# A change to a kernel

A Trainium2 kernel in raw Bass. Each change is traced through the code before it is run; then its result is given, and at the end why.

## The inputs

From the reference program:

~~~python
D_MODEL = 1024
BATCH = 1
SEQ = 512
DEPTH = 2
N_MIXERS = 2
N_HYENA = (DEPTH + 1) // 2
N_RWKV = DEPTH // 2
RMS_EPS = 1e-6
HY_ORDER = 2
HY_N_PROJ = HY_ORDER + 1
HY_SHORT_CONV = 3
HY_EMB = 33
HY_BANDS = (HY_EMB - 1) // 2
HY_FILTER_WIDTH = 64
HY_DECAY_TARGET = 1e-2
HY_FAST_DECAY_PCT = 0.3
HY_SLOW_DECAY_PCT = 1.5
RW_HEAD = 64
RW_HEADS = D_MODEL // RW_HEAD
RW_DECAY_LORA = 64
RW_ICLR_LORA = 64
RW_VRES_LORA = 32
RW_GATE_LORA = 128
RW_GN_EPS = RW_HEAD * 1e-5
RW_N_LERP = 6
D_FF = ((8 * D_MODEL // 3 + 255) // 256) * 256
FFN_CONV = 3
_first_inputs = first_inputs
_narrow_inputs = first_inputs
DEPTH_2 = 1
MLA_HEADS = 4
QK_NOPE_DIM = 64
QK_ROPE_DIM = 32
V_HEAD_DIM = 64
Q_RANK = D_MODEL // 4
KV_RANK = D_MODEL // 8
ROPE_BASE = 10000.0
Q_BLOCK = 128
SG_GROUPS = 4
SG_WIDTH = D_MODEL // 4
SG_CHUNK = 128
CONV_WIDTH = D_MODEL // 4
CONV_K = 3
POOL_WINDOWS = (2, 4, 8, 16)
POOL_WIDTH = D_MODEL // 4
POOL_GROUP = POOL_WIDTH // 4
N_BRANCH = 4
EPS = 1e-6
N_MOD = 6
def setup_inputs(seed=0):
    out = dict(first_inputs(seed))
    for name, value in second_inputs(seed + 1).items():
        if name != "x":
            out[name + "_2"] = value
    for name, value in third_inputs(seed + 2).items():
        if name != "x":
            out[name + "_3"] = value
    return out
def setup_inputs(seed=0):
    import zlib
    import numpy as np
    out = dict(_drawn_inputs(seed))
    spreads = {}
    factors = {'gate_b_2': 3.44,
     'b_dw_3': 5.614,
     'g_conv_ln_3': 3.853,
     'b_conv_ln_3': 3.636,
     'g_out_attn_3': 3.644,
     'g_out_conv_3': 3.742,
     'g_norm2_3': 2.696}
    for name, (base, spread) in spreads.items():
        noise = np.random.default_rng([zlib.crc32(name.encode()), seed]).standard_normal(out[name].shape)
        drawn = base * np.exp(spread * noise) if base else spread * noise
        out[name] = jnp.asarray(drawn.astype(out[name].dtype))
    for name, factor in factors.items():
        out[name] = (out[name] * factor).astype(out[name].dtype)
    return out
~~~

## The kernel

This version passes the check below. Parts that the changes do not touch are left out, as marked.

~~~python
from contextlib import ExitStack, nullcontext
import numpy as np
import concourse.bass as bass
from concourse import mybir
F32 = mybir.dt.float32
F32R = mybir.dt.float32r
I32 = mybir.dt.int32
ACT = mybir.ActivationFunctionType
ALU = mybir.AluOpType
AX = mybir.AxisListType
P = 128
S = 512
D = 1024
DT = D // P
F1 = 2816
F1T = F1 // P
F2T = 4 * D // P
RING = 4
AHEAD = 3
SLAB = 1024
BANKS = 4
# ... lines 22 to 34 left out
AH = 8
# ... lines 36 to 81 left out
STAGE = {}
NSLAB = _tile = _shared = 0
for _name, _n, _s, _all in STREAM:
    STAGE[_name] = Stage(_name, _n, _s, _all, NSLAB, _tile, _shared)
# ... lines 86 to 91 left out
        STAGE[_name].split0, STAGE[_name].run_end = _split, STAGE[_run[-1]].slab0 + STAGE[_run[-1]].slabs
        _split += STAGE[_name].slabs
class Steps:
    def __init__(self, eng, sem):
        self.eng, self.sem, self.n = eng, sem, 0
    def go(self, ins):
        ins.then_inc(self.sem, 1)
        self.n += 1
    def carry(self):
        self.eng.sem_inc(self.sem, 1)
# ... lines 102 to 108 left out
    def tell(self, *sems):
        self.settle()
        for s in sems:
            self.eng.sem_inc(s, 1)
# ... lines 113 to 119 left out
        self.st, self.j, self.it, self.body = st, j, it, body
        self.idx = j if it is None else it * body + j
        self.bank = (st.tile0 + j) % BANKS
# ... lines 123 to 128 left out
def loop_tiles(eng, st, steps=None, body=8):
    full = st.tiles // body if st.per_tile and st.tiles >= 2 * body else 0
    peel = st.tiles - full * body if full else 0
    for j in range(peel):
        yield Tile(st, j, None, body)
    if full:
        if steps:
            steps.restart()
        with eng.Fori(0, full) as it:
            for j in range(peel, peel + body):
                yield Tile(st, j, it, body)
            if steps:
                steps.restart()
    else:
        for j in range(st.tiles):
            yield Tile(st, j, None, body)
def build(nc, d, out):
    ctx = ExitStack()
    with ctx:
        sems = {}
        def sem(name):
            if name not in sems:
                sems[name] = ctx.enter_context(nc.semaphore(name))
            return sems[name]
# ... lines 153 to 160 left out
        _, hyH_high = in_arena(("gap8", 40), ("hyena_high", DT))
        ffG_high, ffG_low, _, ffH = in_arena(("ffn1_high", F1T), ("ffn1_low", F1T), ("gap1", 4), ("ffn1_h", 2 * DT))
        _, f_high, f_low, fH = in_arena(("gap2", 16), ("ffn2_high", F2T // 2), ("ffn2_low", F2T // 2),
                                        ("ffn2_h", 2 * DT))
        _, mixB_high, mixA_low, mixB_low, _, mixA_high = in_arena(
            ("gap5", 24), ("mix_b_high", DT), ("mix_a_low", DT), ("mix_b_low", DT), ("gap6", DT), ("mix_a_high", DT))
        _, bH = in_arena(("gap3", 48), ("in2_h", 2 * DT))
        _, H3_high, _, H3_low = in_arena(("gap4", 21), ("in3_high", DT), ("gap7", 24), ("in3_low", DT))
        _, mask2, _, sel3, _, mask3 = in_arena(("gap9", 30), ("mask2", 1), ("gap10", 4), ("sel3", 3), ("gap11", 10), ("mask3", 1))
# ... lines 170 to 173 left out
        arena = sb("arena", [P, NT, S])
# ... lines 175 to 177 left out
        X = sb("X", [P, DT, S])
        with nc.sbuf_tensor("h_low", [P, DT, S], F32R) as h_low:
            pass
        H = sb("H", [P, DT, S])
        root = sb("root", [P, S])
        par = sb("par", [P, NPAR])
        cst = sb("cst", [P, NCST])
        gp = ctx.enter_context(nc.psum_tensor("gp", [P, BANKS, S], F32))
        aux = ctx.enter_context(nc.psum_tensor("aux", [P, BANKS, S], F32))
        def pcol(name, i=0):
            return par[:, bass.ds(POFF[name] + i, 1)]
# ... lines 189 to 195 left out
        drained = [sem(f"drained{i}") for i in range(BANKS)]
        x_ready = sem("x_ready")
# ... lines 198 to 201 left out
        sq_ready, sq_folded = sem("sq_ready"), sem("sq_folded")
# ... lines 203 to 209 left out
        def bank_wait(pe, t):
            if t.it is not None or t.st.tile0 + t.j >= BANKS:
                pe.wait_ge(drained[t.bank], t.bank_uses())
# ... lines 213 to 233 left out
        def split_first_act(act, name, lo=0, hi=AHEAD):
            st = STAGE[name]
            for s in range(lo, hi):
                split_act(act, st.slab0 + s, st)
        def split_ahead_act(act, t):
            st, per = t.st, t.st.per_tile
            for s in range(per):
                slab = st.slab0 + t.j * per + s
                if t.it is None and slab + AHEAD >= st.run_end:
                    continue
                split_act(act, slab + AHEAD, st, t.it, t.body * per)
        def split_stage_act(act, a, name, body=8):
# ... lines 246 to 261 left out
        def split_pe(pe, name, high, low, ksizes=None, before=None, body=8, beside=None, between=None, opening=0):
            st = STAGE[name]
            kt = ksizes or [DT] * st.per_tile
            def low_wait(t, s):
                j = t.j * st.per_tile + s
                pe.wait_ge(low_ready, st.split0 + j + 1 if t.it is None else
                           t.it * (t.body * st.per_tile) + (st.split0 + j + 1))
            def passes(t, s, i, k):
                if between:
                    between(t.j, k)
                slab, w = st.slab0 + t.j * st.per_tile + s, slice(i * P, (i + 1) * P)
                for q, (wt, x) in enumerate(((w_high, high), (w_high, low), (w_low, high))):
                    last = nc.tensor.matmul(gp[:, t.bank, :], wt[:, slab % RING, w], x(k), start=(k == 0 and q == 0),
                                            stop=(k == sum(kt) - 1 and q == 2))
                return last
            def opened(tiles):
                for k in range(DT):
                    before(k)
                    for t in tiles:
                        if k == 0:
                            bank_wait(pe, t)
                            low_wait(t, 0)
                        last = passes(t, 0, k, k)
                        if k == DT - 1:
                            last.then_inc(slab_done, 1)
            if opening:
                opened([Tile(st, j, None, body) for j in range(opening)])
            for t in loop_tiles(pe, st, None, body):
                if t.it is None and t.j < opening:
                    continue
                if beside:
                    beside(t.j)
                bank_wait(pe, t)
                k = 0
                for s, n in enumerate(kt):
                    low_wait(t, s)
                    for i in range(n):
                        if before and t.j == 0:
                            before(k)
                        last = passes(t, s, i, k)
                        k += 1
                    last.then_inc(slab_done, 1)
        def tiles_of(tensor, base=0):
            return lambda k: tensor[:, base + k, :]
        h_made, h_high = sem("dft_ready"), sem("spec_read")
        def high_act(act, a, high, shift=None, keep=False):
            for k in range(DT):
                n_act.h += 1
                act.wait_ge(h_made, n_act.h)
                bias = None if shift is None else pcol("b_ada3", shift * DT + k)
                if keep:
                    a(nc.scalar.activation(H[:, k, :], H[:, k, :], ACT.Identity, bias=bias))
                if bias is None or keep:
                    nc.scalar.activation(high(k), H[:, k, :], ACT.Copy).then_inc(h_high, 1)
                else:
                    nc.scalar.activation(high(k), H[:, k, :], ACT.Identity, bias=bias).then_inc(h_high, 1)
# ... lines 318 to 334 left out
        def split_norm_dve(dve, v, gain, parts, g0=0):
            n_dve.sums += 1
            n_dve.sq += DT
            dve.wait_ge(stat_ready, n_dve.sums)
            split_h_dve(dve, v, tiles_of(parts), tiles_of(parts, DT), lambda k: nc.vector.scalar_tensor_tensor(
                out=H[:, k, :], in0=X[:, k, :], scalar=pcol(gain, g0 + k), in1=root[:], op0=ALU.mult, op1=ALU.mult))
        def split_gain_act(k, gain, g0, high):
            nc.scalar.activation(high(k), X[:, k, :], ACT.Copy, scale=pcol(gain, g0 + k))
        def split_gain_dve(k, gain, g0, high, low):
            nc.vector.scalar_tensor_tensor(out=low(k), in0=X[:, k, :], scalar=pcol(gain, g0 + k),
                                           in1=high(k).bitcast(F32), op0=ALU.mult, op1=ALU.subtract).then_inc(h_ready, 1)
        def residual_gain_act(act, a, name, gain, g0, high, sq):
            base = n_act.x - DT
            def made(k):
                act.wait_ge(x_ready, base + k + 1)
                split_gain_act(k, gain, g0, high)
                nc.scalar.activation(sq(k), X[:, k, :], ACT.Square).then_inc(sq_ready, 1)
# ... lines 352 to 357 left out
        def residual_gain_dve(dve, v, name, bias, gain, g0, high, low, sq):
            def made(k):
                dve.wait_ge(sq_ready, n_dve.sq + k + 1)
                split_gain_dve(k, gain, g0, high, low)
                if k:
                    fold_dve(v, sq, k)
            for t in loop_tiles(dve, STAGE[name], v):
                consume_wait(dve, t)
# ... lines 366 to 369 left out
                v.tell(drained[t.bank], x_ready)
# ... lines 371 to 376 left out
        def inverse_root(act, a, scale, eps, bank=0, into=None):
# ... lines 378 to 380 left out
            act.wait_ge(sum_ready, n_act.sums)
# ... lines 382 to 385 left out
        def root_dve(dve, v):
            n_dve.sums += 1
            n_dve.sq += DT
            dve.wait_ge(stat_ready, n_dve.sums)
        def h_parts_before(pe):
            n_pe.h += DT
            base = n_pe.h - DT
            return lambda k: pe.wait_ge(h_ready, base + k + 1)
        def split_tile_dve(dve, v, src, high, low, done):
            v(nc.vector.tensor_copy(high, src))
            v.go(nc.vector.tensor_tensor(low, src, high, ALU.subtract))
            v.tell(done)
        def consume_wait(eng, t):
            st = t.st
            if st.per_tile:
                eng.wait_ge(slab_done, t.ready())
            elif t.j < st.tiles - 1:
                eng.wait_ge(shared_done, st.shared0 + t.j + 1)
            else:
                eng.wait_ge(slab_done, st.slab0 + st.slabs)
# ... lines 406 to 408 left out
        def at(base, t, per):
            return base + per * t.j if t.it is None else t.it * (per * t.body) + (base + per * t.j)
        def squares_beside_act(act, a, name, src, sq, src_wait):
            def square(k):
                src_wait(k)
                nc.scalar.activation(sq(k), src(k), ACT.Square).then_inc(sq_ready, 1)
# ... lines 415 to 419 left out
        def norm_act(act, a, n, src, sq, src_wait, scale, eps="eps", root_wait=None, first=None):
            for k in range(n):
# ... lines 422 to 424 left out
                nc.scalar.activation(sq(k), src(k), ACT.Square).then_inc(sq_ready, 1)
# ... lines 426 to 428 left out
        def norm_pe(pe, n, sq):
            if n_pe.sums:
                pe.wait_ge(stat_ready, n_pe.sums)
            for k in range(n):
                n_pe.sq += 1
                pe.wait_ge(sq_ready, n_pe.sq)
                last = nc.tensor.matmul(aux[:, 0, :], ones, sq(k), start=(k == 0), stop=(k == n - 1))
            last.then_inc(sum_ready, 1)
            n_pe.sums += 1
        def folded_norm_pe(pe, sq, apart=True):
            if n_pe.sums:
                pe.wait_ge(stat_ready, n_pe.sums)
            n_pe.folds += 1
            n_pe.sq += DT
            pe.wait_ge(sq_folded, n_pe.folds)
            if apart:
                nc.tensor.matmul(aux[:, 0, :], ones, sq(DT - 2), start=True, stop=False)
                pe.wait_ge(sq_ready, n_pe.sq)
            nc.tensor.matmul(aux[:, 0, :], ones, sq(DT - 1), start=not apart, stop=True).then_inc(sum_ready, 1)
            n_pe.sums += 1
        def constants_pe(n):
            for _ in range(n):
                nc.tensor.matmul(aux[:, 3, :], ones, cst[:, 0:S], start=True, stop=True)
        def fold_dve(v, sq, k):
            v(nc.vector.tensor_tensor(sq(k), sq(k), sq(k - 1), ALU.add))
        def folds_dve(dve, v, sq, n=DT - 1):
            for k in range(1, n):
                dve.wait_ge(sq_ready, n_dve.sq + k + 1)
# ... lines 457 to 465 left out
        n_pe, n_act, n_dve = Count(), Count(), Count()
        Xk, Hk = (lambda k: X[:, k, :]), (lambda k: H[:, k, :])
        def arena_tiles(base):
            return lambda k: arena[:, base + k, :]
        def x_wait(eng, count):
            base = count.x - DT
            def wait(k):
                if base >= 0:
                    eng.wait_ge(x_ready, base + k + 1)
# ... lines 475 to 477 left out
        def pre_norm_act(act, a, first=None):
            norm_act(act, a, DT, Xk, Hk, x_wait(act, n_act), 1.0 / D, first=first)
            n_act.x += DT
        def root_norm_act(act, a):
            norm_act(act, a, 0, None, None, None, 1.0 / D)
            n_act.x += DT
        def pre_norm_dve(dve, v, gain, g0=0):
            norm_dve(dve, v, DT, Xk, lambda k: pcol(gain, g0 + k), Hk, h_ready)
            n_dve.h += DT
        def h_before(pe):
            n_pe.h += DT
            need = n_pe.h
            def before(t):
# ... lines 491 to 493 left out
        def residual_dve(dve, v, name, bias=None, body=8, sq=None, beside=None):
            st = STAGE[name]
            for t in loop_tiles(dve, st, v, body):
                consume_wait(dve, t)
# ... lines 498 to 504 left out
                v.tell(drained[t.bank], x_ready)
# ... lines 506 to 510 left out
        def copy_act(act, a, name, dst, func=ACT.Copy, bias=None, rows=P, done=None, body=8):
            st = STAGE[name]
            for t in loop_tiles(act, st, a, body):
                if st.split0 is not None:
                    split_ahead_act(act, t)
                consume_wait(act, t)
                kw = {} if bias is None else {"bias": bias(t.idx)}
                a.go(nc.scalar.activation(dst(t.idx), gp[0:rows, t.bank, :], func, **kw))
                a.tell(*([drained[t.bank]] + ([done] if done else [])))
# ... lines 520 to 560 left out
        def hyena_pe(pe):
# ... lines 562 to 601 left out
            for j in range(2):
                slot = (st.slab0 + j) % RING
                slab_wait(pe, st.slab0 + j)
                for c in range(2):
# ... lines 606 to 608 left out
                    elif c:
                        for b in range(BANKS):
                            pe.wait_ge(drained[b], 24 // BANKS)
# ... lines 612 to 652 left out
            split_pe(pe, "hy_out", tiles_of(hyH_high), tiles_of(h_low),
                     before=lambda k: pe.wait_ge(hy_ready, k + 1))
        def hyena_act(act, a):
# ... lines 656 to 663 left out
            for k in range(DT):
                nc.scalar.activation(arena[:, hX1 + k, :], X[:, k, :], ACT.Square).then_inc(sq_ready, 1)
            n_act.x += DT
            split_first_act(act, "hy_in", 2)
            for t in loop_tiles(act, STAGE["hy_in"], a, body=24):
# ... lines 669 to 690 left out
                nc.scalar.activation(arena[:, hX1 + t.idx, :], z, ACT.Identity, scale=pcol("hy_conv_w", 24 + t.idx),
                                     bias=pcol("hy_conv_b", t.idx)).then_inc(hy_copied, 1)
# ... lines 693 to 726 left out
        def hyena_dve(dve, v):
# ... lines 728 to 759 left out
            for t in loop_tiles(dve, STAGE["hy_in"], v, body=24):
                consume_wait(dve, t)
# ... lines 762 to 776 left out
                v.tell(drained[t.bank])
# ... lines 778 to 805 left out
            for t in loop_tiles(dve, STAGE["hy_idft"]):
                consume_wait(dve, t)
# ... lines 808 to 816 left out
                v.tell(drained[t.bank], hy_scaled)
# ... lines 818 to 826 left out
        def ffn1_pe(pe, layer):
# ... lines 828 to 831 left out
            split_pe(pe, f"down{layer}", tiles_of(ffG_high), tiles_of(ffG_low), ksizes=[8, 8, 6],
                     before=lambda k: pe.wait_ge(pair_done, layer * F1T + 2 + k + 1))
# ... lines 834 to 873 left out
        def ffn1_act(act, a, layer):
            base = layer * F1T
# ... lines 876 to 879 left out
            for t in loop_tiles(act, STAGE[f"up{layer}"], a):
                tmp, z = arena[:, ffT + t.j % 4, :], gp[:, t.bank, :]
                split_ahead_act(act, t)
                if t.it is None and t.j == 0:
                    root_act(act, a)
                    if layer:
                        act.wait_ge(ada_c, 16)
                        act.wait_ge(stat_ready, n_act.sums)
# ... lines 888 to 891 left out
                act.wait_ge(pair_done, p + (base + 1))
                act.wait_ge(hy_scaled, scaled(layer, t))
                nc.scalar.activation(tmp, z, ACT.Identity, scale=ff_cols(layer, t, 1),
                                     bias=pcol("ff_conv_b", layer * 2 * F1T + t.idx)).then_inc(aff_ready, 1)
# ... lines 896 to 902 left out
            else:
                squares_beside_act(act, a, f"down{layer}", Xk, arena_tiles(ffX2), x_wait(act, n_act))
        def ffn1_dve(dve, v, layer):
            if layer == 0:
                dve.sem_inc(pair_done, 2)
            base = layer * F1T
# ... lines 909 to 919 left out
            for t in loop_tiles(dve, STAGE[f"up{layer}"], v):
                y, z = arena[:, ffT + t.j % 4, :], gp[:, t.bank, :]
                consume_wait(dve, t)
# ... lines 923 to 926 left out
                dve.wait_ge(aff_ready, at(2 * base + 1, t, 1))
# ... lines 928 to 931 left out
                if t.j % 2 == 0:
                    v.tell(drained[t.bank], gate_ready)
                else:
                    v.tell(drained[t.bank])
# ... lines 936 to 1033 left out
        def rwkv_pe(pe):
# ... lines 1035 to 1037 left out
            for n, (w, out, slabs) in enumerate(((side[0], tiles[0], 0), (MU_W, tiles[1], 1), (side[1], tiles[2], 1),
# ... lines 1039 to 1043 left out
                for k in range(DT):
                    if n == 0 and k == 2:
                        folded_norm_pe(pe, arena_tiles(ffX2))
                    if n == 0:
                        pe.wait_ge(x_ready, DT + k + 1)
                    last = nc.tensor.matmul(dst, w[:, k, :], X[:, k, :], start=(k == 0), stop=(k == DT - 1))
                last.then_inc(lora_psum, 1)
                if slabs:
                    pe.wait_ge(lora_psum, F3 + n + 1)
                    pe.sem_inc(slab_done, slabs)
# ... lines 1054 to 1073 left out
            for m in range(3):
                split_pe(pe, MIX_STAGE[m], *(tiles_of(x) for x in MIX_PARTS[m % 2]),
                         before=lambda k, m=m: pe.wait_ge(rw_xx, m * DT + k + 1), beside=key_norms if m == 2 else None)
# ... lines 1077 to 1094 left out
            for b in range(BANKS):
                pe.wait_ge(drained[b], (t0 - b + BANKS - 1) // BANKS)
# ... lines 1097 to 1121 left out
            def opening(it):
# ... lines 1123 to 1298 left out
            split_pe(pe, "rw_o", tiles_of(hyH_high), tiles_of(ffG_high), before=lambda k: pe.wait_ge(yg_ready, k + 1))
        def rwkv_act(act, a):
            root_norm_act(act, a)
            tiles = list(loop_tiles(act, STAGE["rw_lora1"]))
            def raw(n):
# ... lines 1304 to 1306 left out
                a.tell(*([drained[tiles[n].bank]] if n < 4 else []), lora_raw)
# ... lines 1308 to 1331 left out
            for t in loop_tiles(act, STAGE["rw_v"], a):
# ... lines 1333 to 1337 left out
                consume_wait(act, t)
                a.go(nc.scalar.activation(arena[:, wV + t.j, :], gp[:, t.bank, :], ACT.Copy))
                a.tell(drained[t.bank], rkv_ready)
# ... lines 1341 to 1406 left out
        def rwkv_pool(pool, g):
            cols = lambda name, at_, n: par[:, POFF[name] + at_:POFF[name] + at_ + DT].unsqueeze(2).broadcast_to((P, DT, n))
            gain = lambda n: cols("norm_mix", DT, n)
# ... lines 1410 to 1466 left out
        def rwkv_dve(dve, v):
# ... lines 1468 to 1656 left out
            def gate(t):
                consume_wait(dve, t)
# ... lines 1659 to 1665 left out
            def free(t):
                dve.wait_ge(yg_ready, t.j + 1)
                dve.sem_inc(drained[t.bank], 1)
# ... lines 1669 to 1682 left out
            before = []
            for t in loop_tiles(dve, STAGE["rw_g2"]):
# ... lines 1685 to 1689 left out
                if before:
                    low(before[-1])
                if len(before) > 1:
                    free(before[-2])
                before.append(t)
            low(before[-1])
            free(before[-2])
            free(before[-1])
            residual_gain_dve(dve, v, "rw_o", None, "norm_ffn", DT, tiles_of(ffH), tiles_of(ffH, DT),
# ... lines 1699 to 1707 left out
        def final_gain_act(act, a):
            base = n_act.x - DT
            def made(k):
                act.wait_ge(x_ready, base + k + 1)
                split_gain_act(k, "norm_mix_pre2", 0, tiles_of(bH))
                nc.scalar.activation(sq_x(k), X[:, k, :], ACT.Square).then_inc(sq_ready, 1)
                nc.scalar.activation(sq_g(k), X[:, k, :], ACT.Square, scale=pcol("final_norm", k)).then_inc(sq_ready, 1)
            n_act.x += DT
            for t in loop_tiles(act, STAGE["down1"], a):
                if t.j == 0:
                    act.wait_ge(final_scaled, PAST + 1)
                else:
                    made(t.j - 1)
                split_ahead_act(act, t)
            made(DT - 1)
        def final_gain_dve(dve, v, beside):
            def made(k):
                dve.wait_ge(sq_ready, n_dve.sq + 2 * k + 2)
                split_gain_dve(k, "norm_mix_pre2", 0, tiles_of(bH), tiles_of(bH, DT))
                if k:
                    v.go(nc.vector.tensor_tensor(sq_x(k), sq_x(k), sq_x(k - 1), ALU.add))
                    v(nc.vector.tensor_tensor(sq_g(k), sq_g(k), sq_g(k - 1), ALU.add))
            for t in loop_tiles(dve, STAGE["down1"], v):
                consume_wait(dve, t)
                x = X[:, t.j, :]
                v.go(nc.vector.tensor_tensor(x, gp[:, t.bank, :], x, ALU.add))
                v.tell(drained[t.bank], x_ready)
                if t.j:
                    made(t.j - 1)
                beside(t.j)
            made(DT - 1)
            v.tell(sq_folded)
# ... lines 1740 to 1742 left out
        def final_sums_pe(pe):
            n_pe.folds += 1
            n_pe.sq += 2 * DT
            pe.wait_ge(sq_folded, n_pe.folds)
            nc.tensor.matmul(aux[:, 0, :], ones, sq_x(DT - 1), start=True, stop=True)
            nc.tensor.matmul(aux[:, 1, :], ones, sq_g(DT - 1), start=True, stop=True).then_inc(final_sums, 1)
        def final_roots_act(act, a):
# ... lines 1750 to 1758 left out
            n_act.x += DT
# ... lines 1760 to 1767 left out
        def final_norm_dve(dve, v, lo, hi):
            for k in range(lo, hi):
                nc.vector.scalar_tensor_tensor(out=X[:, k, :], in0=X[:, k, :], scalar=pcol("final_norm", k), in1=ROOT_1,
                                               op0=ALU.mult, op1=ALU.mult).then_inc(x_ready, 1)
                n_dve.x += 1
        def in2_scale(dve, v, t):
            consume_wait(dve, t)
# ... lines 1775 to 1783 left out
        def mean_act(act, width):
            n_act.sums += 1
            act.wait_ge(sum_ready, n_act.sums)
            nc.scalar.activation(root[:], aux[:, 0, :], ACT.Copy, scale=1.0 / width).then_inc(stat_ready, 1)
        def centre_dve(dve, v, n, src):
            n_dve.sums += 1
            dve.wait_ge(stat_ready, n_dve.sums)
            for k in range(n):
                v.go(nc.vector.tensor_tensor(src(k), src(k), root[:], ALU.subtract))
            v.tell(ln_c)
        def scale_shift_dve(dve, v, n, src, gain, bias, dst, done):
# ... lines 1795 to 1797 left out
            for k in range(n):
                v(nc.vector.scalar_tensor_tensor(out=dst(k), in0=src(k), scalar=gain(k), in1=root[:],
# ... lines 1800 to 1803 left out
        class Unit:
            def __init__(self, q, k, mask, nk, v, out, root=None, chosen=0):
                self.q, self.k, self.mask, self.nk, self.v, self.out = q, k, mask, nk, v, out
                self.root, self.chosen = root, chosen
# ... lines 1808 to 1848 left out
        def stat(n, i):
            return root[:, 4 * (n % 2) + i:4 * (n % 2) + i + 1]
        def attention_act(act, A, beside=None):
# ... lines 1852 to 1857 left out
            def exp(i):
# ... lines 1859 to 1862 left out
                nc.scalar.activation(A.p(n)[:, 0:u.nk], gp[:, n % A.banks, 0:u.nk], ACT.Exp, bias=stat(n, 1),
                                     scale=A.scale if u.root is None else u.root,
# ... lines 1865 to 1872 left out
        def attention_dve(dve, v, A, beside=None):
            def maximum(i):
                u, n = A.units[i], A.u0 + i
                dve.wait_ge(at_score, n + 1)
                v(nc.vector.tensor_reduce(stat(n, 0), gp[:, n % A.banks, 0:u.nk], AX.X, ALU.max))
                if u.root is None:
                    nc.vector.tensor_scalar(stat(n, 1), stat(n, 0), -A.scale, None, ALU.mult).then_inc(at_max, 1)
                else:
                    nc.vector.tensor_scalar(stat(n, 1), stat(n, 0), u.root, -1.0, ALU.mult, ALU.mult).then_inc(at_max, 1)
# ... lines 1882 to 1887 left out
                p = A.p(n)[:, 0:u.nk]
                nc.vector.tensor_scalar(p, p, stat(n, 3), None, ALU.mult).then_inc(at_norm, 1)
                if i + 2 < len(A.units):
                    maximum(i + 2)
                if beside:
                    beside(i)
# ... lines 1894 to 1912 stand in the diff
                split_ahead_act(act, t)
                consume_wait(act, t)
                act.wait_ge(f_ready, at(base + 1, t, 1))
                a.go(nc.scalar.activation(arena[:, fT + t.j % 2, :], gp[:, t.bank, :], ACT.Relu))
                a.tell(drained[t.bank], relu_ready)
        def ffn2_square_dve(dve, v, b, i):
            base = F2T * (b - 2) + F2H * i
            if base == 0:
                dve.sem_inc(f_ready, 2)
            for t in loop_tiles(dve, STAGE[f"ff1{'ab'[i]}_{b}"], v):
                f = arena[:, fT + t.j % 2, :]
                dve.wait_ge(relu_ready, at(base + 1, t, 1))
                v(nc.vector.tensor_tensor(f, f, f, ALU.mult))
                split_tile_dve(dve, v, f, f_high[:, t.idx, :], f_low[:, t.idx, :], f_ready)
# ... lines 1927 to 1954 left out
        def two_pool(pool, g):
            split_pool(pool, g, ("in2", "gate2a"), 0, AHEAD)
# ... lines 1957 to 1960 left out
            split_pool(pool, g, ("in2", "gate2a"), AHEAD)
            split_pool(pool, g, ("gate2b",))
            ffn2_pool(pool, g, 2)
        def two_pe(pe):
            def beside(j):
                if j == 1:
                    final_sums_pe(pe)
                if j == 6:
                    norm_pe(pe, 2, bsq)
                if j == 8:
                    norm_pe(pe, 1, arena_tiles(bOUT + 2))
# ... lines 1972 to 1974 left out
                if j == 13:
                    norm_pe(pe, 2, arena_tiles(bOUT + 3))
            split_pe(pe, "in2", tiles_of(bH), tiles_of(bH, DT), before=h_parts_before(pe), body=16, beside=beside)
            split_pe(pe, "gate2a", tiles_of(bH), tiles_of(bH, DT))
# ... lines 1979 to 2018 left out
            split_pe(pe, "gate2b", tiles_of(bH), tiles_of(bH, DT))
            for b in range(BANKS):
                pe.wait_ge(drained[b], (STAGE["br2_0"].tile0 - b + BANKS - 1) // BANKS)
# ... lines 2022 to 2043 left out
            last.then_inc(mv_psum, 1)
            pe.wait_ge(mk_ready, MLA_H)
            pe.wait_ge(mv_ready, 1)
            pe.wait_ge(mroped, MLA_H + 1)
            attention_pe(pe, MLA)
            for b in (0, 1):
                branch(b)
# ... lines 2051 to 2060 stand in the diff
            for t in loop_tiles(act, STAGE[name], a):
                consume_wait(act, t)
                a.go(nc.scalar.activation(arena[:, t.j, :], gp[:, t.bank, :], ACT.Copy))
                a.tell(drained[t.bank], ready)
                nc.scalar.activation(arena[:, 8 + t.j, :], arena[:, t.j, :], ACT.Square).then_inc(sq_ready, 1)
                if t.j == DT - 2:
                    split_first_act(act, first)
            norm_act(act, a, 0, None, None, None, 1.0 / D)
        def post_norm_dve(dve, v, gain):
            n_dve.sums += 1
            n_dve.sq += DT
            dve.wait_ge(stat_ready, n_dve.sums)
            for k in range(DT):
                o = arena[:, k, :]
                v(nc.vector.scalar_tensor_tensor(out=o, in0=o, scalar=pcol(gain, k), in1=root[:],
# ... lines 2076 to 2081 stand in the diff
                split_ahead_act(act, t)
                if t.j == 0:
                    final_roots_act(act, a)
                act.wait_ge(in2_scaled, PAST + t.j + 1)
                a.go(nc.scalar.activation(arena[:, t.j, :], gp[:, t.bank, :],
                                          ACT.Gelu_apprx_tanh if bU <= t.j < bCX else ACT.Copy))
                a.tell(drained[t.bank], in2_ready)
                if t.j == 2:
                    for k in range(3):
                        nc.scalar.activation(arena[:, bOUT + k, :], arena[:, bCQ + k, :], ACT.Square).then_inc(sq_ready, 1)
# ... lines 2092 to 2099 left out
                if t.j == 11:
                    act.wait_ge(ln_c, 1)
                    for k in range(2):
                        nc.scalar.activation(arena[:, bOUT + 3 + k, :], arena[:, bV + k, :], ACT.Square).then_inc(sq_ready, 1)
                if t.j == 13:
                    inverse_root(act, a, 1.0 / 256, "eps")
            def gates(name, first, free):
                for t in loop_tiles(act, STAGE[name], a, body=16):
                    split_ahead_act(act, t)
# ... lines 2109 to 2113 left out
                    a.tell(drained[t.bank])
# ... lines 2115 to 2122 left out
            split_first_act(act, "gate2b")
# ... lines 2124 to 2135 left out
                nc.scalar.activation(arena[0:NOPE, bQ + 4 + h, :], gp[0:NOPE, h, :], ACT.Copy).then_inc(mk_ready, 1)
            act.wait_ge(mv_psum, 1)
            nc.scalar.activation(VM, aux[:, 2:4, :].rearrange("p a (c n) -> p (a c) n", c=2),
                                 ACT.Copy).then_inc(mv_ready, 1)
            attention_act(act, MLA)
            act.wait_ge(at_pv, len(mla_units))
            act.wait_ge(sg_psum, 2)
# ... lines 2143 to 2153 stand in the diff
            ang, s, c, t = ANG[RP], SIN[RP], COS[RP], TMP[RP]
            if step == 0:
                v(nc.vector.tensor_copy(ang, POS[RP].bitcast(I32)))
                v(nc.vector.tensor_scalar(ang, ang, const("invf")[RP], None, ALU.mult))
                v(nc.vector.tensor_copy(s, ang))
            elif step == 1:
                reduce_angle(v, nc.vector, s, t)
# ... lines 2161 to 2169 left out
        def two_dve(dve, v):
            def latent(n, base, gain):
                norm_dve(dve, v, n, arena_tiles(base), lambda k: pcol(gain, k), arena_tiles(base), lat_ready)
# ... lines 2173 to 2229 left out
            def gated(b):
                for t in loop_tiles(dve, STAGE[f"br2_{b}"]):
                    g, m = arena[:, bG + (b % 2) * DT + t.j, :], H[:, t.j, :]
                    consume_wait(dve, t)
                    if b == 2:
                        v.go(nc.vector.tensor_tensor(m, gp[:, t.bank, :], g, ALU.mult))
                        v.tell(drained[t.bank], merged)
                    else:
                        v(nc.vector.tensor_tensor(g, gp[:, t.bank, :], g, ALU.mult))
                        dve.sem_inc(drained[t.bank], 1)
# ... lines 2240 to 2252 left out
                x = arena[RP, bKR, :] if h == 0 else arena[RP, bQ + h - 1, :]
                dve.wait_ge(mrot, h + 1)
                v.go(nc.vector.tensor_tensor(TMP[RP], aux[RP, 0, :], SIN[RP], ALU.mult))
                v(nc.vector.tensor_tensor(x, x, COS[RP], ALU.mult))
                v.go(nc.vector.tensor_tensor(x, x, TMP[RP], ALU.add))
                v.tell(mroped)
            attention_dve(dve, v, MLA)
# ... lines 2260 to 2269 stand in the diff
                consume_wait(dve, t)
                v.go(nc.vector.tensor_tensor(o, gp[:, t.bank, :], o, ALU.add))
                v.tell(drained[t.bank], o_sum)
                if t.j == DT - 2:
                    folds_dve(dve, v, arena_tiles(8))
            post_norm_dve(dve, v, "norm_ffn_post2")
        trig_done = sem("trig_done")
# ... lines 2277 to 2324 left out
        pair_stat = lambda i, kind: root[:, 8 * (i % 2) + 2 * kind:8 * (i % 2) + 2 * kind + 2]
# ... lines 2326 to 2346 left out
        def relus_of(table, j):
            return [n for (tile, _), heads in table.items() if tile == j for n in heads]
# ... lines 2349 to 2352 left out
        def three_pool(pool, g):
            run = ("in3a", "in3b")
            split_pool(pool, g, run, 0, AHEAD)
            pool.wait_ge(x_ready, 7 * DT)
            pool.dma_start(ROTC, d["rotc"]).then_inc(rot_in, 16)
            pool.dma_start(ROTS, d["rots"]).then_inc(rot_in, 16)
            split_pool(pool, g, run, AHEAD, 11)
# ... lines 2360 to 2417 left out
        def three_pe(pe):
            norm_pe(pe, DT, Hk)
            constants_pe(3)
# ... lines 2421 to 2456 left out
            def head_sums_of(i):
                n_pe.sq += 1
                pe.wait_ge(sq_ready, n_pe.sq)
                if i == 0:
                    pe.wait_ge(cv_own, 1)
                for b in range(4):
                    at = b * 2 * AH + 2 * i
                    last = nc.tensor.matmul(aux[:, 0, at:at + 2], hsq(i)[:, b * P:(b + 1) * P], bones[:, 0:P:HD],
# ... lines 2465 to 2490 left out
            split_pe(pe, "in3a", tiles_of(H3_high), tiles_of(H3_low), before=h_parts_before(pe), between=beside_in3a, opening=AHEAD)
            split_pe(pe, "in3b", tiles_of(H3_high), tiles_of(H3_low), between=beside_in3b)
# ... lines 2493 to 2511 left out
            for b in range(BANKS):
                pe.wait_ge(drained[b], (STAGE["out3"].tile0 - b + BANKS - 1) // BANKS)
# ... lines 2514 to 2543 left out
            folded_norm_pe(pe, Hk)
# ... lines 2545 to 2628 left out
        def three_act(act, a):
# ... lines 2630 to 2639 left out
            def keep(t, tile):
                dst, src = arena[:, tile, :], gp[:, t.bank, :]
                if dQ <= tile < dV:
# ... lines 2643 to 2647 left out
                    a.tell(drained[t.bank], in3_ready, sq_ready)
                else:
                    a.go(nc.scalar.activation(dst, src, ACT.Sigmoid if dCG <= tile < dIQ else ACT.Copy))
                    a.tell(drained[t.bank], in3_ready)
            round_masks_act(a, mask3)
            for t in loop_tiles(act, STAGE["in3a"]):
# ... lines 2654 to 2661 left out
                consume_wait(act, t)
                keep(t, IN3[t.j])
            for t in loop_tiles(act, STAGE["in3b"]):
# ... lines 2665 to 2670 left out
                consume_wait(act, t)
# ... lines 2672 to 2681 left out
            for t in loop_tiles(act, STAGE["v3"]):
                relus(relus_of(V3_INDEX, t.j))
                consume_wait(act, t)
                a.go(nc.scalar.activation(arena[:, dV + t.j, :], gp[:, t.bank, :], ACT.Copy))
                a.tell(drained[t.bank])
# ... lines 2687 to 2702 left out
            def square(k, done):
                nc.scalar.activation(CV_SQ(k), arena[:, dCV + k, :], ACT.Square).then_inc(done, 1)
# ... lines 2705 to 2785 left out
        def modulated_norm_dve(dve, v, gain, high, low, shift=None):
# ... lines 2787 to 2791 left out
        def gated_residual_dve(dve, v, name, gate, body=8, sq=None):
            for t in loop_tiles(dve, STAGE[name], v, body):
                consume_wait(dve, t)
# ... lines 2795 to 2797 left out
                v.tell(drained[t.bank], x_ready)
# ... lines 2799 to 2801 left out
        def three_dve(dve, v):
# ... lines 2803 to 2828 left out
            def scores(qb):
                sc = SCORE[:, 0:(qb + 1) * P]
                for h in range(AH):
# ... lines 2832 to 2839 left out
                    dve.sem_inc(ix_used, 1)
# ... lines 2841 to 2939 left out
        def store(sp):
            for k in range(DT):
                sp.wait_ge(x_ready, DT * (X_UPDATES - 1) + k + 1)
                sp.dma_start(out[k], X[:, k, :]).then_inc(out_stored, 16)
# ... lines 2944 to 2993 left out
        def _(sp):
            w = d["weights"]
            sp.dma_start(par[:], d["par"]).then_inc(par_in, 16)
            for k in range(DT // 2):
                sp.dma_start(X[:, 2 * k:2 * k + 2, :], d["x"][:, 2 * k:2 * k + 2, :]).then_inc(x_in[k], 16)
# ... lines 2999 to 3020 left out
        def _(pool):
# ... lines 3022 to 3026 left out
        def _(pe):
# ... lines 3028 to 3030 left out
        def _(act):
# ... lines 3032 to 3035 left out
        def _(dve):
# ... lines 3037 to 3040 left out
        def _(sp):
# ... lines 3042 to 3131 left out
def weight_stream(a):
# ... lines 3133 to 3136 left out
    parts = {
# ... lines 3138 to 3172 left out
    for (n, _, _, s), part in zip(STREAM, out):
# ... lines 3174 to 3255 left out
~~~

## The check

Each version is built for the chip and then run in the instruction-level simulator with its race detector on. The run must end, and the outputs must be finite and agree with the reference within bounds. A version can fail by a data race, a semaphore race, a deadlock, NaN or inf, wrong values, a read of memory that it has not written, or a refusal by the build. The simulator fills memory that was never written with NaN and refuses most reads of bytes that still belong to an earlier tile.

## Change 1, to the kernel above

~~~diff
--- before.py
+++ after.py
@@ -1894,19 +1894,40 @@
         relu_ready, f_ready, o_sum = sem("relu_ready"), sem("f_ready"), sem("o_sum")
         fT = 64
         F2H = F2T // 2
-        def ffn2_pe(pe, b):
+        def ffn2_pe(pe, b, between=None):
             before = h_parts_before(pe)
             for i, half_ in enumerate("ab"):
                 if i:
                     split_pe(pe, f"ff1{half_}_{b}", tiles_of(fH), tiles_of(fH, DT))
                 else:
-                    split_pe(pe, f"ff1{half_}_{b}", tiles_of(fH), tiles_of(fH, DT), before=before, body=16,
-                             opening=AHEAD)
+                    split_pe(pe, f"ff1{half_}_{b}", tiles_of(fH), tiles_of(fH, DT), before=before, body=32,
+                             opening=AHEAD, between=between)
                 first = F2T * (b - 2) + F2H * i + 2
                 split_pe(pe, f"ff2{half_}_{b}", tiles_of(f_high), tiles_of(f_low), ksizes=[DT] * 2,
                          before=lambda k: pe.wait_ge(f_ready, first + k + 1))
         def ffn2_pool(pool, g, b):
             split_pool(pool, g, (f"ff1a_{b}", f"ff2a_{b}", f"ff1b_{b}", f"ff2b_{b}"))
+        square_ready = sem("square_ready")
+        def ffn2_rooted_act(act, a, b, i):
+            base = F2T * (b - 2) + F2H * i
+            for t in loop_tiles(act, STAGE[f"ff1{'ab'[i]}_{b}"], a):
+                f = arena[:, fT + t.j % 2, :]
+                split_ahead_act(act, t)
+                act.wait_ge(relu_ready, at(base + 1, t, 1))
+                a.go(nc.scalar.activation(f, f, ACT.Square))
+                a.tell(square_ready)
+        def ffn2_rooted_dve(dve, v, b, i):
+            base = F2T * (b - 2) + F2H * i
+            if base == 0:
+                dve.sem_inc(f_ready, 2)
+            for t in loop_tiles(dve, STAGE[f"ff1{'ab'[i]}_{b}"], v):
+                f = arena[:, fT + t.j % 2, :]
+                consume_wait(dve, t)
+                v.go(nc.vector.scalar_tensor_tensor(out=f, in0=gp[:, t.bank, :], scalar=0.0, in1=root[:],
+                                                    op0=ALU.max, op1=ALU.mult))
+                v.tell(drained[t.bank], relu_ready)
+                dve.wait_ge(square_ready, at(base + 1, t, 1))
+                split_tile_dve(dve, v, f, f_high[:, t.idx, :], f_low[:, t.idx, :], f_ready)
         def ffn2_relu_act(act, a, b, i):
             base = F2T * (b - 2) + F2H * i
             for t in loop_tiles(act, STAGE[f"ff1{'ab'[i]}_{b}"], a):
@@ -2051,10 +2072,8 @@
             pe.wait_ge(merged, 4 * DT)
             stream_pe(pe, "out2", lambda k, t: H[:, k, :])
             folded_norm_pe(pe, arena_tiles(8))
-            constants_pe(3)
-            norm_pe(pe, DT, Hk)
-            constants_pe(3)
-            ffn2_pe(pe, 2)
+            constants_pe(6)
+            ffn2_pe(pe, 2, lambda j, k: folded_norm_pe(pe, Hk, apart=False) if (j, k) == (AHEAD, 4) else None)
             folded_norm_pe(pe, arena_tiles(8))
             constants_pe(3)
         def post_norm_act(act, a, name, ready, first):
@@ -2076,6 +2095,24 @@
                                                  op0=ALU.mult, op1=ALU.mult))
                 nc.vector.tensor_tensor(X[:, k, :], X[:, k, :], o, ALU.add).then_inc(x_ready, 1)
             n_dve.x += DT
+        def post_norm_parts_dve(dve, v, gain, pre, parts):
+            def made(k):
+                dve.wait_ge(sq_ready, n_dve.sq + k + 1)
+                split_gain_dve(k, pre, 0, tiles_of(parts), tiles_of(parts, DT))
+            root_dve(dve, v)
+            for k in range(DT):
+                o = arena[:, k, :]
+                v(nc.vector.scalar_tensor_tensor(out=o, in0=o, scalar=pcol(gain, k), in1=root[:],
+                                                 op0=ALU.mult, op1=ALU.mult))
+                nc.vector.tensor_tensor(X[:, k, :], X[:, k, :], o, ALU.add).then_inc(x_ready, 1)
+                if k:
+                    made(k - 1)
+            made(DT - 1)
+            for k in range(1, DT):
+                fold_dve(v, Hk, k)
+            v.tell(sq_folded)
+            n_dve.x += DT
+            n_dve.h += DT
         o_ready = sem("o_ready")
         def two_act(act, a):
             for t in loop_tiles(act, STAGE["in2"], a, body=16):
@@ -2143,11 +2180,14 @@
             for i in range(2):
                 nc.scalar.activation(arena[:, bOUT + i, :], aux[:, 1 + i, :], ACT.Copy).then_inc(mla_out, 1)
             post_norm_act(act, a, "out2", o_ready, "ff1a_2")
-            pre_norm_act(act, a)
-            high_act(act, a, tiles_of(fH))
-            ffn2_relu_act(act, a, 2, 0)
+            for k in range(DT):
+                act.wait_ge(x_ready, n_act.x - DT + k + 1)
+                split_gain_act(k, "norm_ffn_pre2", 0, tiles_of(fH))
+                nc.scalar.activation(Hk(k), X[:, k, :], ACT.Square).then_inc(sq_ready, 1)
+            root_norm_act(act, a)
+            ffn2_rooted_act(act, a, 2, 0)
             copy_act(act, a, "ff2a_2", arena_tiles(0), done=o_ready)
-            ffn2_relu_act(act, a, 2, 1)
+            ffn2_rooted_act(act, a, 2, 1)
             squares_beside_act(act, a, "ff2b_2", arena_tiles(0), arena_tiles(8), lambda k: act.wait_ge(o_sum, k + 1))
             norm_act(act, a, 0, None, None, None, 1.0 / D)
         def trig_dve(v, step):
@@ -2260,10 +2300,10 @@
             for b in (0, 1):
                 gated(b)
             folds_dve(dve, v, arena_tiles(8))
-            post_norm_dve(dve, v, "norm_mix_post2")
-            split_norm_dve(dve, v, "norm_ffn_pre2", fH)
-            ffn2_square_dve(dve, v, 2, 0)
-            ffn2_square_dve(dve, v, 2, 1)
+            post_norm_parts_dve(dve, v, "norm_mix_post2", "norm_ffn_pre2", fH)
+            root_dve(dve, v)
+            ffn2_rooted_dve(dve, v, 2, 0)
+            ffn2_rooted_dve(dve, v, 2, 1)
             for t in loop_tiles(dve, STAGE["ff2b_2"], v):
                 o = arena[:, t.idx, :]
                 dve.wait_ge(o_ready, DT + t.j + 1)
~~~

### Trace

1. Hunks in order.
 - `ffn2_pe` gains `between`; the first half passes `body=32` and `between`. This touches the `gp` banks, `aux` bank 0, `low_ready` and `sq_folded`.
 - New `ffn2_rooted_act` and `ffn2_rooted_dve` work on `arena[fT + t.j % 2]`, `gp`, `root`, `relu_ready`, `square_ready`, `drained` and `f_ready`.
 - The PE tail: `norm_pe(pe, DT, Hk)` goes, and `folded_norm_pe(pe, Hk, apart=False)` runs at `(j, k) == (AHEAD, 4)`.
 - New `post_norm_parts_dve` touches `X`, `fH`, `H`, `sq_ready`, `h_ready` and `sq_folded`.
 - `two_act`: a loop of gains and squares, then `root_norm_act`, then the rooted loop.
 - `two_dve` calls the new functions.

2. Loop shapes. F2T = 4·1024/128 = 32, so `F2H` = 16 tiles for `ff1a_2`. A slab holds 1024 columns, that is 8 k-blocks of 128, so `per_tile` is 1, as `kt = [DT] * st.per_tile` with K = 1024 requires. On PE, `body=32` gives 16 >= 64 false, so all 16 tiles are unrolled with `it` None. On ACT and DVE, the default body 8 gives 16 >= 16 true, full = 2, peel = 0: all tiles run inside `Fori(0, 2)` with j = 0..7. Is `t.j == 3` then met once on PE? Yes: j runs 0..15 without repeats, and the opening covers 0..2. The norm is issued once, inside tile 3 before its k = 4 passes.

3. DVE counts in `post_norm_parts_dve`. `root_dve` adds DT to `n_dve.sq` and waits for the post-norm statistic. Then `made(k)` waits for `n_dve.sq + k + 1`. ACT gives one `sq_ready` per k after writing `fH` high k and `H[k]`, itself gated on `x_ready`, `n_act.x - DT + k + 1`. Does ACT's index fit? `root_norm_act` adds DT to `n_act.x` only afterwards, the same place where `pre_norm_act` added it after its own waits with base `count.x - DT`. First trip: DVE updates X[0], then X[1], then waits for ACT's square 0. Last trip: `made(7)` follows the X[7] update. No cycle lies here, and `h_ready` gets 8 increments, matching `h_parts_before`.

4. Folds. `fold_dve` for k = 1..7 runs after `made(7)`, so all eight squares have landed, and `v.tell(sq_folded)` settles first. PE's `folded_norm_pe` waits for `sq_folded` and with `apart=False` issues one matmul over `sq(7)` with `start=True, stop=True`. The sum is complete. The `aux` target is bank 0 while the open group of tile 3 is in a `gp` bank, so the flag clear does not reach that group; the Trainium skill's PSUM page limits the clear to the bank written.

5. Arithmetic. relu(z)·root, with z the product of weights and X·gain, equals relu(z·root), since root is positive. Squaring it gives the old quantity. The immediate 0.0 with `ALU.max` and `root[:]` as second input leave one PSUM input and one SBUF tensor, which the PSUM page permits for VectorE.

6. The order on ACT. After `post_norm_act(act, a, "out2", o_ready, "ff1a_2")` come the eight gain/square pairs, then `root_norm_act(act, a)`, then `ffn2_rooted_act(act, a, 2, 0)`. `root_norm_act` calls `norm_act(act, a, 0, ...)`, which is to give the root for the statistic that PE sums; by its role it waits on `sum_ready`, as `inverse_root` prints with `act.wait_ge(sum_ready, n_act.sums)`. The sum it needs is the one PE issues at (3, 4). Question: can PE reach (3, 4) while ACT sits there?

7. What PE needs on the way. `opened` for tiles 0, 1, 2 calls `low_wait(t, 0)`, needing `low_ready` at split0 + 1, + 2, + 3. These slabs come from `split_first_act(act, first)` in `post_norm_act` at `t.j == DT - 2`, with `lo=0, hi=AHEAD`, that is slabs 0, 1, 2. The `before(k)` waits are met by step 3. The opening completes.

8. Tile 3. The main loop skips j < 3, then for j = 3 runs `bank_wait(pe, t)` and `low_wait(t, s)` with s = 0: `pe.wait_ge(low_ready, st.split0 + 3 + 1)`. This stands before any `passes`, so before k = 4 and its `between`. Slab 3 must already be split, high and low.

9. Who splits slab 3? On ACT, `split_ahead_act` for tile j handles `slab + AHEAD`, so tile 0 handles slab 3. For `ff1a_2` the only such call is in `ffn2_rooted_act`, `split_ahead_act(act, t)`, in the first trip of the `Fori`, which stands after `root_norm_act`. Could an earlier place supply it? `split_first_act` ends at slab 2. The loop over k in `two_act` has no split. `out2` is read by `stream_pe`, and `post_norm_act` contains no `split_ahead_act`. `two_pool` calls `ffn2_pool`, but that is the Pool half of the work.

10. Could Pool finish slab 3 without ACT? The bodies of `split_act` and `split_pool` are left out. The printed structure has ACT call `split_act` for each slab of a run, and PE wait only on `low_ready` before reading both `w_high` and `w_low` of that slab. One semaphore covers both only if the low part follows ACT's high part. Likewise printed `ffn1_act` and the `in2` loop place `split_ahead_act(act, t)` ahead of the root work at `t.j == 0`, whereas here it falls behind.

11. The cycle: ACT in `root_norm_act` needs the sum; PE's sum stands behind `low_wait` of tile 3; that needs slab 3; its split stands behind `root_norm_act` on ACT. DVE cannot break it: it sits in the second `root_dve(dve, v)` on `stat_ready`. The removed code had `norm_pe` ahead of `ffn2_pe`, so on PE the sum stood behind no `low_wait` of that stage.

12. Remaining places, briefly. In `ffn2_rooted_dve` the DVE waits for `square_ready` at base + 1 + j, which ACT gives after `relu_ready` at the same number; the pair alternates. The two `f` slots are reused only after the same tile's split, in DVE order. The second half uses base 16 and continues both counts. No other failure shows.

13. Forecast. The cycle in step 11 is met on every schedule, before any later value can be wrong. It rests on ACT's split being needed for slab 3, which the left-out body of `split_act` could alone contradict. The run should stop with ACT, PE and DVE waiting for one another.

Verdict before the run: it deadlocks (chance of passing: 7 in 100).

### Result

The version deadlocked.

~~~text
DeadlockException: Deadlock detected!
simulate(): machine quiescent with 32 timeline(s) still parked — deadlock:
  core 0 I-1129: parked on SemWait { wait: SyncWait { sync_type: semaphore, id: 123, ant_name: Some("high_ready"), wait_mode: sem_ge_reg, wait_value: None, wait_reg: Some("Pool_tmp_1126") }, receive_overhead_ns: 35 }
  core 0 I-11649: parked on SemWait { wait: SyncWait { sync_type: semaphore, id: 124, ant_name: Some("low_ready"), wait_mode: sem_ge_imm, wait_value: Some(252), wait_reg: None }, receive_overhead_ns: 29 }
  core 0 I-18291: parked on SemWait { wait: SyncWait { sync_type: semaphore, id: 118, ant_name: Some("sum_ready"), wait_mode: sem_ge_imm, wait_value: Some(10), wait_reg: None }, receive_overhead_ns: 8 }
~~~

## Trying a fix

Steps 8, 9 and 11 found this fault: ACT's `sum_ready` wait for 10 stands before `split_ahead_act`, while PE waits for `low_ready` 252, likely slab 3's count, and Pool for `high_ready`. A repair can issue the sum before tile 3's `low_wait`; the opening needs only slabs already split.

~~~diff
--- before.py
+++ after.py
@@ -2074,5 +2074,5 @@
             folded_norm_pe(pe, arena_tiles(8))
             constants_pe(6)
-            ffn2_pe(pe, 2, lambda j, k: folded_norm_pe(pe, Hk, apart=False) if (j, k) == (AHEAD, 4) else None)
+            ffn2_pe(pe, 2, lambda j, k: folded_norm_pe(pe, Hk, apart=False) if (j, k) == (AHEAD - 1, DT - 1) else None)
             folded_norm_pe(pe, arena_tiles(8))
             constants_pe(3)
~~~

The sum now comes once, before tile 2's last passes in the opening. It needs the eight squares and the folds, which wait for ACT and DVE but for no slab beyond the first three. ACT can then make the root and split slab 3. The open groups are in `gp`, the sum in `aux` bank 0. The new wait for `sq_folded` closes no cycle. The risk left is a later fault hidden by this one, such as the added `n_dve.h` count, whose users are left out. Chance of passing: 84 in 100.

The patched version passed the check.

The run confirms that issuing the sum at `(AHEAD - 1, DT - 1)` ends the deadlock with correct outputs; it was not run on a chip. It does not settle that 252 is slab 3's count, a guess, as `split0` is left out. The patch cures the fault. PE gives up running tile 2's last passes and tile 3's first four k-blocks before the folds end. "The open groups" is false: only tile 2's group is open there.

## Why change 1 failed

A wait that stands before a signal in one engine's program order must not need anything that the signal releases. Here the sum that ACT awaits stood behind a PE wait for a slab whose split ACT had yet to issue. The rule comes from the code and the message.

Before the change, `norm_pe(pe, DT, Hk)` stood ahead of `ffn2_pe`, so on PE the sum stood behind no `low_wait` of that stage.

A chip would hang too: the Trainium skill's page on hangs lists unsatisfiable semaphore waits as a cause (not run).

The trace in hindsight. The forecast was right, by the real cause. Steps 8 and 9 decided it, and both hold: tile 3 needs `split0` + 4, and `split_first_act` with `hi=AHEAD` ends at slab 2.

Steps 6 and 10 rested on left-out lines, the wait in `norm_act` and the bodies of the split functions. The parked `sum_ready` wait supports the first, and Pool parked on `high_ready` (its register value is not printed) supports the second. The patched version leaves ACT's order alone and only issues the sum ahead of tile 3, so its pass fits both readings. Step 13 is too strong where it says that the body of `split_act` could "alone" contradict the forecast: the left-out lines of `norm_act` could have done so too. DVE's wait in step 11 is not among the printed timelines, so it remains likely.

To carry over. When a norm's sum is moved into the middle of a streamed matmul, list every weight slab that PE needs before that point, and check that the engine awaiting the sum has issued its share of each slab's preparation first.
